# A change to a kernel

A Trainium2 kernel in raw Bass. Each change is traced through the code before it is run; then its result is given, and at the end why.

## The inputs

From the reference program:

~~~python
D_MODEL = 2048
BATCH = 1
SEQ = 128
DEPTH = 1
DEC_BATCH = 1
DEC_SEQ = 256
PAST_LEN = 128
GRID_W = 64
D_MIX = D_MODEL
GLA_WIDTH = D_MIX // 2
GLA_HEADS = 4
GLA_DV = GLA_WIDTH // GLA_HEADS
GLA_DK = GLA_DV // 2
GLA_KDIM = GLA_HEADS * GLA_DK
GLA_RANK = 16
GLA_TAU = 16.0
GLA_CHUNK = 64
HY_WIDTH = D_MIX - GLA_WIDTH
HY_ORDER = 2
HY_SHORT = 3
HY_BANDS = 16
HY_PE_DIM = 1 + 2 * HY_BANDS
HY_FILTER_HIDDEN = 64
HY_TARGET = 1e-2
HY_FAST_PCT = 0.3
HY_SLOW_PCT = 1.5
N_GROUPS = 4
EXP_PER_GROUP = 4
N_EXPERTS = N_GROUPS * EXP_PER_GROUP
TOP_K_IN_GROUP = 2
D_EXPERT = D_MODEL // 4
N_IN_COLS = 2 * GLA_KDIM + 2 * GLA_WIDTH + 2 * GLA_RANK + (HY_ORDER + 1) * HY_WIDTH
EPS = 1e-6
kernel_name = 'hybrid_gla_hyena_hmoe_diffusion_step'
~~~

The reference program's inputs, by name, type and shape:

~~~text
x_prompt: float32 [1, 128, 2048]
x_sample: float32 [1, 256, 2048]
c: float32 [1, 2048]
state_gla_fwd: float32 [1, 1, 4, 128, 256]
state_gla_bwd: float32 [1, 1, 4, 128, 256]
c_ctx: float32 [2048]
w_ada: float32 [1, 2048, 12288]
b_ada: float32 [1, 12288]
g_pre_mix: float32 [1, 2048]
g_post_mix: float32 [1, 2048]
g_pre_ffn: float32 [1, 2048]
g_post_ffn: float32 [1, 2048]
w_in: float32 [1, 2048, 6176]
w_dec_f: float32 [1, 16, 512]
b_dec_f: float32 [1, 512]
w_dec_b: float32 [1, 16, 512]
b_dec_b: float32 [1, 512]
g_gla: float32 [1, 256]
hy_conv_w: float32 [1, 3, 3072]
hy_conv_b: float32 [1, 3072]
hy_w1: float32 [1, 33, 64]
hy_b1: float32 [1, 64]
hy_w2: float32 [1, 64, 64]
hy_b2: float32 [1, 64]
hy_w3: float32 [1, 64, 4096]
hy_freq: float32 [1, 64]
hy_bias: float32 [1, 2, 1024]
g_hy: float32 [1, 1024]
w_out: float32 [1, 2048, 2048]
w_router_grp: float32 [1, 2048, 4]
b_router_grp: float32 [1, 4]
w_router_exp: float32 [1, 2048, 16]
b_router_exp: float32 [1, 16]
w_exp_gate: float32 [1, 16, 2048, 512]
w_exp_up: float32 [1, 16, 2048, 512]
w_exp_down: float32 [1, 16, 512, 2048]
~~~

## The kernel

This version passes the check below. Parts that the changes do not touch are left out, as marked.

~~~python
import math
from contextlib import ExitStack
import numpy as np
import concourse.bass as bass
from concourse import mybir
F32 = mybir.dt.float32
I32 = mybir.dt.int32
ALU = mybir.AluOpType
ACT = mybir.ActivationFunctionType
AX = mybir.AxisListType
P = 128
D = 2048
KT = D // P
SEQ, DEC = 128, 256
NT = (SEQ + DEC) // P
TOK = NT * P
COND = [0, 1, 1]
HEADS, DK, DV, CHUNK = 4, 128, 256, 64
NCH = TOK // CHUNK
# ... lines 20 to 23 left out
BANDS, HID = 16, 64
PE_DIM = 1 + 2 * BANDS
NG, EPG = 4, 4
NE = NG * EPG
DE = 512
EPS = 1e-6
NCOL = 512
COL_Q, COL_K, COL_V, COL_G = 0, 512, 1024, 2048
COL_LR, COL_HY = 3072, 3104
SLOT = 4096
RING = 3
BLK = 64
MAXB = NE + (2 * TOK - 2) // BLK
Y_ROWS = NE * BLK + 3 * DEC
NO_ROW = 4096
MAGIC = 1.5 * 2.0 ** 23
TWO_PI_HI = 6.28125
TWO_PI_LO = 2 * math.pi - TWO_PI_HI
PI_SAFE = 3.1415925
TILES = [[0], [1, 2]]
NROW = 6
COS, SIN, COS_ODD, SIN_ODD, BACK = 0, 1, 2, 3, 4
NTAB = 10
def shape_constants():
    ident = np.eye(P, dtype=np.float32)
    tri = np.triu(np.ones((P, P), np.float32), 1)
    sel = np.zeros((P, 2, P), np.float32)
    for j in range(4):
        for c in range(2):
            sel[32 * j + c, c] = 1
    total = np.zeros((P, 32), np.float32)
    for j in range(4):
        total[32 * j + np.arange(NG + NE), np.arange(NG + NE)] = 1
# ... lines 57 to 64 stand in the diff
    masks[:, 0] = same & (i[:, None] <= i[None, :])
    masks[:, 1] = same & (i[:, None] >= i[None, :])
    w = (i + 0.5) * np.pi / P
    even, odd = np.outer(i, w), np.outer(i + 0.5, w)
    ahead = [np.cos(even), np.sin(even), np.cos(odd), np.sin(odd)]
    back = [m.T / n for m, n in zip(ahead[:2] + ahead, (P, P, 2 * P, 2 * P, 2 * P, 2 * P))]
    dft = np.stack(ahead + back, 1)
    pe, decay = np.zeros((PE_DIM, TOK), np.float32), np.zeros((P, NT, HYW), np.float32)
    bands = np.linspace(1e-4, BANDS - 1, BANDS, dtype=np.float32).astype(np.float64)
    rate = np.abs(np.linspace(math.log(1e-2) / 1.5, math.log(1e-2) / 0.3, HYW, dtype=np.float32))
    for tiles in TILES:
        n = P * len(tiles)
        for a, t in enumerate(tiles):
            taps = (len(tiles) * i + a).astype(np.float64)
            ang = (2 * np.pi * taps / n)[:, None] * bands
            t01 = taps / (n - 1)
            pe[:, t * P:(t + 1) * P] = np.concatenate([t01[:, None], np.cos(ang), -np.sin(ang)], 1).T
            decay[:, t] = np.exp(-t01[:, None] * rate.astype(np.float64))
    return dict(k_base=base, k_masks=masks, k_dft=dft.astype(np.float32).reshape(P, -1), k_pe=pe, k_decay=decay)
N_ROWS = BLK + MAXB + 2 + TOK // BLK + MAXB + 1
class Engine:
    def __init__(self, eng, step_sem):
        self.e, self.step, self.n, self.last = eng, step_sem, {}, None
    def op(self, ins, sem=None):
        sem = self.step if sem is None else sem
        ins.then_inc(sem, 1)
        self.n[sem.name] = self.n.get(sem.name, 0) + 1
        self.last = (sem, self.n[sem.name])
    def sync(self):
        self.e.wait_ge(*self.last)
# ... lines 95 to 99 left out
AT_GAIN = AT_MOD + 6 * NCOL
# ... lines 101 to 103 left out
def build(nc, T):
    ctx = ExitStack()
    with ctx:
        def sb(name, shape, dt=F32):
            return ctx.enter_context(nc.sbuf_tensor("s_" + name, shape, dt))
        sems = {}
        def S(name):
            if name not in sems:
                sems[name] = ctx.enter_context(nc.semaphore(name))
            return sems[name]
        mem = sb("mem", [P, MEM])
        ring_mem = mem[:, 0:AT_ARENA]
        arena = mem[:, AT_ARENA:AT_HT]
# ... lines 117 to 123 stand in the diff
        attm = sb("attm", [P, 2, 2, P])
        sT = sb("sT", [P, KT, 32])
        modT = sb("modT", [P, 2, 2, KT])
        colA = sb("colA", [P, 50])
        colB = sb("colB", [P, 96])
        hdn = sb("hdn", [P, TOK])
        stat = sb("stat", [P, 64])
        decs = sb("decs", [P, 2, HEADS, NCH])
        one_col = sb("one_col", [P, 2, 32])
        slot_i = sb("slot_i", [P, 2, NT], I32)
        wpair = sb("wpair", [P, 2, NT])
# ... lines 135 to 140 stand in the diff
        sel = base[:, 2 * P:4 * P].rearrange("p (c m) -> p c m", c=2)
        total = base[:, 4 * P:4 * P + 32]
        at_row = 4 * P + 32
        pos_row = base[:, at_row:at_row + BLK]
        blk_row = base[:, at_row + BLK:at_row + BLK + MAXB + 2]
# ... lines 146 to 151 stand in the diff
            assert start + n <= ARENA, (start, n)
            v = arena[0:rows, start:start + n]
            if len(shape) == 1:
                return v
            names = "abcde"[:len(shape)]
            sizes = dict(zip(names, shape))
# ... lines 158 to 161 left out
        w1s = region(24576, HID, rows=PE_DIM)
        w2s = region(24640, 2 * HID, rows=HID)
        pe_sb = region(24768, TOK, rows=PE_DIM)
        ftmp = region(23552, 2, TOK)
        rowsA = region(25856, P, rows=50)
        rowsB = region(25984, P, rows=96)
# ... lines 168 to 193 left out
        def at(start, *shape, rows=P):
            v = mem[0:rows, start:start + int(np.prod(shape))]
# ... lines 196 to 198 left out
        br = mem[:, AT_GAIN + 512:AT_GAIN + 512 + NG + NE]
        rt_at = [AT_GAIN + 544]
        rT = region(23040, TOK)
        def small(*shape):
            v = at(rt_at[0], *shape)
            rt_at[0] += int(np.prod(shape))
            assert rt_at[0] <= MEM
            return v
        r_log, r_ex, r_grp = small(NT, NG + NE), small(2, NT, 4), small(NT, 4)
        r_t4, r_pri, r_oh = small(NT, 4), small(NT, 4), small(2, NT, 4)
        r_top, r_t1, r_pg, r_m2 = small(NT), small(NT), small(NT), small(NT)
        r_one, r_pair, r_slot = small(2, NT, NE), small(NT, NE), small(NT, NE)
# ... lines 211 to 216 stand in the diff
        def weights(e, j):
            i = (LOADS_A_EXPERT * e + j) % len(MOE_SLOTS)
            return mem[:, MOE_SLOTS[i]:MOE_SLOTS[i] + SLOT].rearrange("p (k n) -> p k n", k=8 if j < 4 else 2)
        hgT = at(43008, KT, BLK)
        heT = at(43008 + KT * BLK, 4, BLK)
        hg = at(AT_MOD, D, rows=BLK)
        he = at(AT_MOD + D, DE, rows=BLK)
        sg = at(AT_GAIN + 512, DE, rows=BLK)
        ysl = at(AT_GAIN + 1024, 2, NCOL)
        yga_at = [MOE_SLOTS[i] + o for i in (6, 7, 8) for o in (0, D)]
# ... lines 227 to 232 stand in the diff
        uses, used = {}, {b: [] for b in range(8)}
        def nth_read(reader, key):
            names = used[uses[key][0]]
            return sum(reader in uses[k][1] for k in names[:uses[key][2]])
        def wait_read(eng, reader, key):
            eng.wait_ge(S(f"free_{reader}{uses[key][0]}"), nth_read(reader, key))
        def take(pe, bank, key, readers=("dve",)):
            assert key not in uses, key
            if used[bank]:
                for r in uses[used[bank][-1]][1]:
                    wait_read(pe, r, used[bank][-1])
            uses[key] = (bank, readers, len(used[bank]) + 1)
            used[bank].append(key)
        def filled(key):
            return S(f"full{uses[key][0]}")
        def read(eng, key):
            bank, _, nth = uses[key]
            eng.wait_ge(S(f"full{bank}"), nth)
            return bank
        def freed(reader, key):
            return S(f"free_{reader}{uses[key][0]}")
# ... lines 254 to 256 left out
        def next_slot(pe, src):
            i = len(loads)
            slot = i % RING if i < KT else (i - KT + 1) % 2
            nth = 1 + sum(n == slot for n, _ in loads)
# ... lines 261 to 263 left out
        def slot_done(ins, key=None):
            if key is None:
                n = 1 + sum(s is S("ring_used") for s, _ in released)
                ins.then_inc(S("ring_used"), 1)
                released.append((S("ring_used"), n))
            else:
                ins.then_inc(filled(key), 1)
                released.append((filled(key), uses[key][2]))
# ... lines 272 to 280 left out
        CHUNKS, PIECES = 16, 4
# ... lines 282 to 289 left out
        def piece_src(n):
            q, a, b = chunk_place(n // PIECES)
            rows = n % PIECES * 4 * P
# ... lines 293 to 303 left out
        def wait_chunk_summed(eng, m):
            if m in CLOSING:
                bank, _, nth = uses[chunk_key(m)]
# ... lines 307 to 316 left out
        def _(pe):
            mm, tr = nc.tensor.matmul, nc.tensor.transpose
# ... lines 319 to 321 left out
            tr(ps[:, 5, 0:50], rowsA, ident[0:50, 0:50]).then_inc(filled("colA"), 1)
            pe.wait_ge(S("in_rowsB"), 32)
            take(pe, 4, "colB")
            tr(ps[:, 4, 0:96], rowsB, ident[0:96, 0:96]).then_inc(filled("colB"), 1)
            pe.wait_ge(S("in_mlp"), 16 * 9)
            take(pe, 3, "hid1")
            mm(ps[0:HID, 3, 0:TOK], w1s, pe_sb, start=True, stop=True).then_inc(filled("hid1"), 1)
            def ada_sum(m):
# ... lines 330 to 340 left out
                mi.then_inc(filled(key) if m in CLOSING else S("chunk_summed"), 1)
            ada_at = [0]
            def ada_step():
# ... lines 344 to 346 left out
                for n in range(8):
# ... lines 348 to 353 left out
                    if k == KT - 1 and n == 3:
                        m.then_inc(filled(key), 1)
                slot_done(m, key if k == KT - 1 else None)
            def x_turn(kt):
# ... lines 358 to 360 left out
                m.then_inc(filled(f"xT{kt}"), 1)
            pe.wait_ge(S("sT_ready"), 2)
            for k in range(KT):
                ada_step()
                if k == KT - 8:
                    pe.wait_ge(S("hid_ready"), 1)
                    take(pe, 3, "hid2")
                    mm(ps[:, 3, 0:TOK], w2s, ftmp[0:HID, 1, :], start=True, stop=True).then_inc(filled("hid2"), 1)
# ... lines 369 to 372 left out
            def mod_columns(q, bank):
# ... lines 374 to 376 left out
                m.then_inc(filled(f"modT{q}"), 1)
# ... lines 378 to 381 left out
            def project_half(key, kind, w, col0, kh, readers=("act",), between=None, banks=(0, 1, 2, 3)):
                n = 4 if kind == "fm" else NT
                v = next_slot(pe, w_block(w, kh * 8 * P, col0))
                for m_ in range(n):
# ... lines 386 to 400 left out
                    if kh == 1 and m_ < n - 1:
                        m.then_inc(filled(bk), 1)
# ... lines 403 to 415 left out
            m.then_inc(filled("lr"), 1)
            wait_read(pe, "act", "lr")
            pe.wait_ge(S("in_dec"), 128)
            for d in range(2):
                for h in range(HEADS):
                    take(pe, 4 + h % 2, f"la{d}{h}", ("act", "dve"))
                    mm(ps[:, 4 + h % 2, 0:TOK], wdec[:, d, h * DK:(h + 1) * DK], lrT,
                       start=True, stop=True).then_inc(filled(f"la{d}{h}"), 1)
# ... lines 424 to 426 left out
            for d in range(2):
                pe.wait_ge(S("ks_ready"), d + 1)
                for t in range(NT):
# ... lines 430 to 432 left out
                    m.then_inc(filled(f"ks{d}{t}"), 1)
            project("g0", "tm", w_in, COL_G)
            project("g1", "tm", w_in, COL_G + NCOL)
            def gla_updates(h):
                wait_read(pe, "act", "ks12")
                wait_read(pe, "act", "v1_2")
                for i in range(5):
                    for d in range(2):
# ... lines 441 to 445 left out
                        m.then_inc(filled(f"upd{h}{i}{d}"), 1)
            def gla_scores(h, t):
# ... lines 448 to 451 left out
                m.then_inc(filled(f"att{h}{t}"), 1)
            def gla_output(h, t):
# ... lines 454 to 467 left out
                m.then_inc(filled(f"o{h}{t}"), 1)
# ... lines 469 to 475 left out
            def hy_turn(hb, part):
                wait_read(pe, "dve", f"hy{hb}{part}_3")
                for t in range(NT):
# ... lines 479 to 483 left out
                    m.then_inc(filled(key), 1)
            def transform(src, table, key, bank, readers):
                take(pe, bank, key, readers)
                mm(ps[:, bank, :], dft[:, table, :], src, start=True, stop=True).then_inc(filled(key), 1)
            def filter_taps(ho):
# ... lines 489 to 491 left out
                for t in range(NT):
                    for d in range(2):
                        half, key = slice(HID * d, HID * (d + 1)), f"f{ho}{t}{d}"
                        take(pe, (7, 4, 5, 6, 7, 4)[2 * t + d], key)
                        mm(ps[:, uses[key][0], :], hdn[half, t * P:(t + 1) * P], w3[half, :], start=True,
                           stop=True).then_inc(filled(key), 1)
            def filter_norms(ho):
                pe.wait_ge(S("absf_ready"), NT * (ho + 1))
                for s, tiles in enumerate(TILES):
# ... lines 501 to 503 left out
                    m.then_inc(filled(f"norm{ho}{s}"), 1)
# ... lines 505 to 520 left out
            def conv_back(ho):
                for t in range(NT):
# ... lines 523 to 527 left out
                    m.then_inc(filled(f"c{ho}{t}"), 1)
# ... lines 529 to 544 left out
            def turn_y(g, banks):
                pe.wait_ge(*((S("ygla_ready"), NT * HEADS), (S("yhy_ready"), NT))[g])
                for kt in range(8):
# ... lines 548 to 554 left out
                    m.then_inc(filled(f"yT{g}{kt}"), 1)
# ... lines 556 to 574 left out
            for t in range(NT):
                pe.wait_ge(S("x2_scaled"), t + 1)
                for g in range(4):
# ... lines 578 to 582 left out
                    m.then_inc(filled(key), 1)
# ... lines 584 to 587 left out
            for k in range(KT):
                j = k % 4
                m = mm(ps[32 * j:32 * j + 32, 5, 0:TOK], wr[:, k, :], hT[:, k, :], start=(k < 4), stop=(k >= KT - 4),
                       skip_group_check=True)
            m.then_inc(filled("routerT"), 1)
            def turn_back(t):
                for g in range(4):
                    key, bank = f"h2{t}{g}", (0, 1, 2, 4)[g]
                    take(pe, bank, key, ("act",))
                    for i in range(4):
                        m = tr(ps[:, bank, i * P:(i + 1) * P], hT[:, 4 * g + i, t * P:(t + 1) * P], ident)
                    m.then_inc(filled(key), 1)
            turn_back(0)
            wait_read(pe, "act", "routerT")
            take(pe, 6, "router")
            for t in range(NT):
                m = mm(ps[:, 6, t * 32:t * 32 + 32], rT[:, t * P:(t + 1) * P], total, start=True, stop=True,
                       skip_group_check=True)
            m.then_inc(filled("router"), 1)
# ... lines 607 to 609 left out
            take(pe, 3, "rank")
            for t in range(NT):
                for s in range(t + 1):
                    mm(ps[:, 3, t * NE:(t + 1) * NE], tri if s == t else ones[:, :], r_pair[:, s, :], start=(s == 0),
                       stop=(s == t), skip_group_check=True)
            for s in range(NT):
                m = mm(ps[:, 3, NT * NE:(NT + 1) * NE], ones[:, :], r_pair[:, s, :], start=(s == 0),
                       stop=(s == NT - 1), skip_group_check=True)
            m.then_inc(filled("rank"), 1)
            def turn_rows():
                for i in range(2):
                    for q in range(8):
                        k = 8 * i + q
                        m = tr(ps[:, 2 + i, q * BLK:(q + 1) * BLK], hg[:, k:D:KT], ident[0:BLK, 0:BLK])
                    m.then_inc(S("x_turns"), 1)
            pe.wait_ge(S("slots_ready"), 1)
            take(pe, 7, "index")
            mm(ps[0:BLK, 7, 0:MAXB + 1], ones[:, 0:BLK], none_row, start=True, stop=False)
# ... lines 628 to 633 stand in the diff
            for j in range(LOADS_A_EXPERT):
                pe.sem_inc(S(f"used{j}"), 1)
            pe.sem_inc(S("x_turns"), 1)
            pe.wait_ge(S("x_gathered"), 16)
            turn_rows()
            def weights_in(e, j):
                i = LOADS_A_EXPERT * e + j
                pe.wait_ge(S(f"w{i % len(MOE_SLOTS)}"), 16 * (i // len(MOE_SLOTS) + 1))
            def expert_block(e, b):
                pe.wait_ge(S("he_ready"), b + 1)
                pe.wait_ge(S("x_turned"), b * 2 + 2)
                for kh in range(2):
                    for which in range(2):
                        weights_in(e, 2 * kh + which)
                    for k in range(8):
                        for which in range(2):
                            half = slice(BLK * which, BLK * (which + 1))
                            m = mm(ps[half, 0, :], hgT[:, kh * 8 + k, :], weights(e, 2 * kh + which)[:, k, :],
                                   start=(kh + k == 0), stop=(kh * 8 + k == KT - 1), skip_group_check=True)
                            if k == 7:
                                m.then_inc(S(f"used{2 * kh + which}"), 1)
                pe.wait_ge(S("x_gathered"), b * 16 + 32)
                pe.nop(nofuse=True)
                turn_rows()
                pe.wait_ge(S("he_ready"), b + 2)
                pe.nop(nofuse=True)
                for q in range(4):
                    m = tr(ps[:, 1, q * BLK:(q + 1) * BLK], he[:, q:DE:4], ident[0:BLK, 0:BLK])
                m.then_inc(S("he_turns"), 1)
                pe.wait_ge(S("he_turned"), b + 2)
                pe.wait_ge(S("y_read_act"), b + 1)
                pe.wait_ge(S("y_read_dve"), b + 1)
# ... lines 666 to 674 stand in the diff
            first = 0
            for e in range(NE):
                end = pe.value_load(tab_i[0:1, e:e + 1], min_val=1, max_val=MAXB)
                with pe.Fori(first, end) as b:
                    expert_block(e, b)
                first = end
            pe.wait_ge(S("y_read_act"), nblk + 1)
            pe.wait_ge(S("y_read_dve"), nblk + 1)
            pe.nop(nofuse=True)
            for c in range(2):
                for j in range(4):
                    key = f"gate1{j}{c}"
                    take(pe, 4 * c + j, key)
                    mm(ps[:, 4 * c + j, :], sel[32 * j:32 * j + 2, c, :], mod[32 * j:32 * j + 2, 5, :],
                       start=True, stop=True).then_inc(filled(key), 1)
        @block.sync
        def _(sp):
            sp.dma_start(rowsA[0:16, :], T["c_ctx"].rearrange("(k p) -> k p", p=P)).then_inc(S("in_rowsA"), 16)
            sp.dma_start(rowsA[16:32, :], T["c"][0].rearrange("(k p) -> k p", p=P)).then_inc(S("in_rowsA"), 16)
            sp.dma_start(rowsA[32:40, :], T["g_hy"][0].rearrange("(k p) -> k p", p=P)).then_inc(S("in_rowsA"), 16)
            sp.dma_start(rowsA[40:42, :], T["g_gla"][0].rearrange("(k p) -> k p", p=P)).then_inc(S("in_rowsA"), 16)
            sp.dma_start(rowsA[42:46, :], T["b_dec_f"][0].rearrange("(k p) -> k p", p=P)).then_inc(S("in_rowsA"), 16)
            sp.dma_start(rowsA[46:50, :], T["b_dec_b"][0].rearrange("(k p) -> k p", p=P)).then_inc(S("in_rowsA"), 16)
            sp.dma_start(base[:, :], T["k_base"]).then_inc(S("in_base"), 16)
# ... lines 699 to 740 left out
            sp.wait_ge(filled("router"), uses["router"][2])
# ... lines 742 to 761 left out
        def _(pool):
# ... lines 763 to 767 left out
            g.op(nc.gpsimd.memset(ones[:, :], 1.0))
# ... lines 769 to 777 left out
            bias = T["b_ada"][0].rearrange("(q j n) -> j q n", j=4, n=NCOL)
            for c in range(2):
                pool.dma_start(mod[c:P:32, :, :], bias).then_inc(S("in_rows"), 16)
            for i, name in enumerate(("g_pre_mix", "g_post_mix", "g_pre_ffn", "g_post_ffn")):
                for c in range(2):
                    pool.dma_start(gain[c:P:32, i, :], T[name].rearrange("a (j n) -> (a j) n", j=4)
# ... lines 784 to 787 left out
            for j in range(4):
                r = 32 * j
                pool.dma_start(wdec[r:r + RANK, 0, :], T["w_dec_f"][0]).then_inc(S("in_dec"), 16)
                pool.dma_start(wdec[r + RANK:r + 2 * RANK, 1, :], T["w_dec_b"][0]).then_inc(S("in_dec"), 16)
            pool.dma_start(masks[:, :, :], T["k_masks"]).then_inc(S("in_masks"), 16)
            w3v = T["hy_w3"][0].rearrange("h (d o c) -> h d o c", d=2, o=2)
# ... lines 794 to 799 left out
            for h in range(HEADS):
                if h == 0:
                    pool.wait_ge(S("ks_ready"), 2)
                else:
                    wait_read(pool, "dve", f"o{h - 1}2")
                for d, name in enumerate(("state_gla_fwd", "state_gla_bwd")):
                    pool.dma_start(Sst[:, d, 2, :], T[name][0, 0, h]).then_inc(S("in_s0"), 16)
                wait_read(pool, "dve", f"upd{h}11")
                for d, name in enumerate(("new_fwd", "new_bwd")):
# ... lines 809 to 815 stand in the diff
            pool.dma_start(dft, T["k_dft"].rearrange("p (i m) -> p i m", m=P)).then_inc(S("in_dft"), 16)
            for hb in range(2):
                for o in range(2):
                    ho = 2 * hb + o
                    cols = slice(hb * HALF, (hb + 1) * HALF)
                    if ho > 0:
                        pool.wait_ge(S("taps_read"), ho)
                        load_w3(hb, o)
                        if ho == 2:
                            pool.dma_start(decay, T["k_decay"][:, :, cols]).then_inc(S("in_decay"), 16)
                        pool.wait_ge(S("G_done"), ho)
                    pool.dma_start(biasr, T["hy_bias"][0, o:o + 1, cols].broadcast_to([P, HALF])).then_inc(S("in_bias"), 16)
# ... lines 828 to 842 left out
            wrg, wre = T["w_router_grp"][0], T["w_router_exp"][0]
            pool.dma_start(wr[:, :, 0:NG], wrg.rearrange("(k p) n -> p k n", p=P)).then_inc(S("in_router"), 16)
            pool.dma_start(wr[:, :, NG:NG + NE], wre.rearrange("(k p) n -> p k n", p=P)).then_inc(S("in_router"), 16)
            pool.dma_start(br[:, 0:NG], T["b_router_grp"].broadcast_to([P, NG])).then_inc(S("in_router"), 16)
            pool.dma_start(br[:, NG:NG + NE], T["b_router_exp"].broadcast_to([P, NE])).then_inc(S("in_router"), 16)
            pool.wait_ge(S("h_stored"), 16 * NT)
            pool.wait_ge(S("tables_ready"), 1)
            wait_read(pool, "dve", "index")
            nblk = pool.value_load(tab_i[0:1, NE - 1:NE], min_val=NE, max_val=MAXB)
            last = pool.value_load(tab_i[0:1, NE - 2:NE - 1], min_val=1, max_val=MAXB - 1)
            def fetch(b):
                pool.wait_ge(S("x_turns"), b * 2 + 1)
                pool.nop(nofuse=True)
                nc.gpsimd.tensor_copy(idx_now[:, :], idx_i[:, bass.ds(b, 1)]).then_inc(S("idx_in"), 1)
                pool.wait_ge(S("idx_in"), b + 1)
                pool.nop(nofuse=True)
                pool.indirect_dma_start(out=hg, out_offset=None, in_=h_dram,
                                        in_offset=bass.IndirectOffsetOnAxis(ap=idx_now[:, :], axis=0),
                                        bounds_check=TOK - 1, oob_is_err=False).then_inc(S("x_gathered"), 16)
            def gather_y(index, tiles):
                for t in tiles:
                    for r in range(2):
                        i = r * NT + t
                        pool.indirect_dma_start(out=yga[t][r], out_offset=None, in_=y_dram,
# ... lines 867 to 887 stand in the diff
        @block.scalar
        def _(act):
            a = Engine(act, S("act_step"))
            A = nc.scalar.activation
            def load(dst, src, sem):
                act.dma_start(dst, src).then_inc(S(sem), 16)
            load(rowsB[0:72, :], T["hy_conv_w"][0].rearrange("j (m p) -> (j m) p", p=P), "in_rowsB")
            load(rowsB[72:96, :], T["hy_conv_b"][0].rearrange("(m p) -> m p", p=P), "in_rowsB")
            b2, freq = T["hy_b2"].rearrange("a h -> h a"), T["hy_freq"].rearrange("a h -> h a")
            for dst, src in ((w1s, T["hy_w1"][0]), (w2s[:, 0:HID], T["hy_w2"][0]), (w2s[:, HID:2 * HID], T["hy_w2"][0]),
                             (pe_sb, T["k_pe"]), (fcol[0:HID, 0:1], T["hy_b1"].rearrange("a h -> h a")),
# ... lines 899 to 923 left out
            def h_columns(name):
                for kt in range(KT):
                    b = read(act, f"{name}{kt}")
# ... lines 927 to 970 left out
            for hb, part, ho in HYENA_BLOCKS:
# ... lines 972 to 976 left out
                for m_ in range(4):
                    key, c = f"hy{hb}{part}_{m_}", part * 8 + hb * 4 + m_
                    b = read(act, key)
                    a.op(A(hyT[:, m_, :], ps[:, b, 0:TOK], ACT.Identity, bias=colB[:, 72 + c:73 + c],
                           scale=colB[:, 24 + c:25 + c]), freed("act", key))
# ... lines 982 to 998 left out
            def y_columns(g):
                for kt in range(8):
                    key = f"yT{g}{kt}"
                    b = read(act, key)
                    c = 40 + kt % 2 if g == 0 else 32 + kt
                    a.op(A(hT[:, 8 * g + kt, :], ps[:, b, 0:TOK], ACT.Copy, scale=colA[:, c:c + 1]), freed("act", key))
# ... lines 1005 to 1010 left out
            def h_columns2(t):
                for g in (0, 2):
                    b = read(act, f"h2T{t}{g}")
                    for i in range(4):
                        kt = 4 * g + i
                        a.op(A(hT[:, kt, t * P:(t + 1) * P], ps[:, b, i * P:(i + 1) * P], ACT.Identity,
                               bias=modT[:, 0, COND[t], kt:kt + 1], scale=modT[:, 1, COND[t], kt:kt + 1]),
                             freed("act", f"h2T{t}{g}") if i == 3 else None)
# ... lines 1019 to 1026 stand in the diff
            for nb in range(4):
                for t in range(NT):
                    key = f"wo{nb}_{t}"
                    b = read(act, key)
# ... lines 1031 to 1036 stand in the diff
                    if nb == 3:
                        norm_tile(t)
            h_columns2(1)
            h_columns2(2)
            b = read(act, "routerT")
            a.op(A(rT, ps[:, b, 0:TOK], ACT.Copy), freed("act", "routerT"))
            def h_rows(t):
                for g in range(4):
                    b = read(act, f"h2{t}{g}")
                    a.op(A(h_tm[:, t, g * NCOL:(g + 1) * NCOL], ps[:, b, :], ACT.Copy), freed("act", f"h2{t}{g}"))
# ... lines 1047 to 1049 left out
            h_rows(1)
            h_rows(2)
            def turned(value):
                for i in range(2):
                    act.wait_ge(S("x_turns"), value + i)
                    A(hgT[:, 8 * i:8 * i + 8, :].rearrange("p k s -> p (k s)"), ps[:, 2 + i, :],
# ... lines 1056 to 1064 stand in the diff
                act.wait_ge(S("he_ready"), b + 1)
# ... lines 1066 to 1078 stand in the diff
            weigh(0)
            for t in range(NT):
                if t + 1 < NT:
                    weigh(t + 1)
                act.wait_ge(S("y_added"), t + 1)
                squares(yga[t][0], y_sb[:, 0, :], 32 + t)
# ... lines 1085 to 1087 left out
        def _(dve):
# ... lines 1089 to 1091 left out
            def inverse_roots(col, n):
                rms_n[0] += 1
                dve.wait_ge(S("rms"), rms_n[0])
                v.op(ve.reciprocal(stat[:, col:col + n], stat[:, col:col + n]))
                v.sync()
            v.op(ve.memset(stat[:, 62:63], EPS), S("eps_ready"))
            b = read(dve, "colA")
            v.op(ve.tensor_copy(colA[:, :], ps[:, b, 0:50]), freed("dve", "colA"))
            b = read(dve, "colB")
            v.op(ve.tensor_copy(colB[:, :], ps[:, b, 0:96]), freed("dve", "colB"))
            def sine_argument(key, bcol, n_rows):
                b = read(dve, key)
                u, n = ftmp[0:n_rows, 0, :], ftmp[0:n_rows, 1, :]
                v.op(ve.tensor_scalar(u, ps[0:n_rows, b, 0:TOK], fcol[0:n_rows, bcol:bcol + 1], fcol[0:n_rows, 2:3],
                                      ALU.add, ALU.mult),
                     freed("dve", key))
# ... lines 1108 to 1140 left out
            def ada_pieces(m, which):
# ... lines 1142 to 1144 left out
                for i in which:
                    n = PIECES * m + i
                    dve.wait_ge(S(f"piece{n % 2}"), 32 * (n // 2 + 1))
                    for k in range(4):
                        for c in range(2):
# ... lines 1150 to 1152 left out
                            else:
                                if c == 0:
                                    v.sync()
                                last = (k == 3 and c == 1)
# ... lines 1157 to 1159 left out
                if which[-1] == PIECES - 1:
                    dve.sem_inc(S("chunk_ready"), 1)
# ... lines 1162 to 1191 left out
            LAST = (CHUNK - 1, 0)
            chunks = lambda x: x.rearrange("p h (c s) -> p (h c) s", s=CHUNK)
            for d in range(2):
# ... lines 1195 to 1201 left out
                last = chunks(Bb[d])[:, :, LAST[d]:LAST[d] + 1].to_broadcast([P, HEADS * NCH, CHUNK])
# ... lines 1203 to 1219 left out
            def state_updates(h):
                for i in range(5):
# ... lines 1222 to 1225 left out
                    for d in range(2):
                        c, old, new = SCAN[d][i]
                        key = f"upd{h}{i}{d}"
                        upd, sem = ps[:, read(dve, key), 0:DV], freed("dve", key)
# ... lines 1230 to 1272 left out
            def filter_sums(ho, meanwhile):
# ... lines 1274 to 1280 left out
                dve.sem_inc(S("taps_read"), 1)
# ... lines 1282 to 1287 left out
                dve.wait_ge(filled(f"norm{ho}1"), uses[f"norm{ho}1"][2])
# ... lines 1289 to 1388 left out
            def h_columns2(t):
                for g in (1, 3):
                    b = read(dve, f"h2T{t}{g}")
                    for i in range(4):
                        kt = 4 * g + i
                        v.op(ve.tensor_scalar(hT[:, kt, t * P:(t + 1) * P], ps[:, b, i * P:(i + 1) * P],
                                              modT[:, 1, COND[t], kt:kt + 1], modT[:, 0, COND[t], kt:kt + 1],
                                              ALU.mult, ALU.add), freed("dve", f"h2T{t}{g}") if i == 3 else None)
# ... lines 1397 to 1413 left out
            for nb in range(4):
# ... lines 1415 to 1422 left out
                for t in range(NT):
                    b = read(dve, f"wo{nb}_{t}")
                    v.op(ve.tensor_tensor(y_sb[:, t, js], y_sb[:, t, js], ps[:, b, :], ALU.mult), freed("dve", f"wo{nb}_{t}"))
                    if nb == 3:
                        v.sync()
                        norm_tile(t)
            h_columns2(1)
            h_columns2(2)
            for i in range(4):
                v.op(ve.memset(r_pri[:, :, i:i + 1], float(4 - i)))
            b = read(dve, "router")
            lg = ps[:, b, 0:NT * 32].rearrange("p (t e) -> p t e", e=32)[:, :, 0:NG + NE]
            dve.wait_ge(S("in_router"), 64)
            def step(ins, sem=None):
                v.op(ins, sem)
                v.sync()
            def over(x, n):
                return x.unsqueeze(2).to_broadcast([P, NT, n])
            step(ve.tensor_tensor(r_log, lg, br.unsqueeze(1).to_broadcast([P, NT, NG + NE]), ALU.add), freed("dve", "router"))
            def first_largest(x, out, top):
                step(ve.tensor_reduce(top, x, AX.X, ALU.max))
                step(ve.tensor_tensor(r_t4, x, over(top, 4), ALU.is_equal))
                step(ve.tensor_tensor(r_t4, r_t4, r_pri, ALU.mult))
                step(ve.tensor_reduce(r_t1, r_t4, AX.X, ALU.max))
                step(ve.tensor_tensor(out, r_t4, over(r_t1, 4), ALU.is_equal))
            glog, elog = r_log[:, :, 0:NG], r_log[:, :, NG:NG + NE]
            first_largest(glog, r_grp, r_top)
            step(ve.tensor_tensor(r_ex[:, 0], glog, over(r_top, 4), ALU.subtract))
# ... lines 1451 to 1455 left out
            step(ve.tensor_reduce(r_ex[:, 1].rearrange("p t e -> p (t e)"), r_sel.rearrange("p t (e g) -> p (t e) g", g=NG),
                                  AX.X, ALU.add))
            step(ve.tensor_reduce(r_top, r_ex[:, 1], AX.X, ALU.max))
            step(ve.tensor_tensor(r_ex[:, 1], r_ex[:, 1], over(r_top, 4), ALU.subtract), S("exp_arg"))
            dve.wait_ge(S("exp_done"), 1)
            step(ve.tensor_reduce(r_pg, r_ex[:, 0], AX.X, ALU.add))
            step(ve.reciprocal(r_pg, r_pg))
            first_largest(r_ex[:, 1], r_oh[:, 0], r_top)
# ... lines 1464 to 1480 stand in the diff
                                  over_row.unsqueeze(1).to_broadcast([P, NE, TOK // BLK]), ALU.is_gt))
            step(ve.tensor_reduce(r_nb, r_cmp, AX.X, ALU.add))
            step(ve.tensor_tensor_scan(r_end, ones[:, 0:NE], r_nb, 0.0, ALU.mult, ALU.add))
            step(ve.tensor_tensor(r_first, r_end, r_nb, ALU.subtract))
            rank = ps[:, b, 0:NT * NE].rearrange("p (t e) -> p t e", e=NE)
            step(ve.scalar_tensor_tensor(out=r_slot, in0=r_first.unsqueeze(1).to_broadcast([P, NT, NE]), scalar=float(BLK),
                                         in1=rank, op0=ALU.mult, op1=ALU.add), freed("dve", "rank"))
# ... lines 1488 to 1490 left out
            step(ve.tensor_reduce(r_sl, r_one.rearrange("p r t e -> p (r t) e"), AX.X, ALU.add))
# ... lines 1492 to 1495 left out
            v.op(ve.tensor_tensor(r_blk, r_step[:, :, 0:MAXB + 1], r_step[:, :, 1:MAXB + 2], ALU.subtract))
            step(ve.scalar_tensor_tensor(out=r_pos, in0=r_n, scalar=-float(BLK), in1=r_sl, op0=ALU.mult, op1=ALU.add))
            for i in range(2 * NT):
                v.op(ve.tensor_scalar(r_tok[:, i, :], pos_row, r_pos[:, i:i + 1], tok_less[:, i % NT:i % NT + 1],
                                      ALU.is_equal, ALU.mult), S("slots_ready") if i == 2 * NT - 1 else None)
# ... lines 1501 to 1507 stand in the diff
            step(ve.tensor_tensor(r_pos, r_sl, r_n, ALU.add))
            v.op(ve.tensor_copy(early_i[:, :], r_pos))
            step(ve.tensor_tensor(r_n, r_sl, r_n, ALU.subtract))
            step(ve.tensor_scalar(r_n, r_n, float(NO_ROW), None, ALU.add))
            step(ve.tensor_copy(late_i[:, :], r_n), S("slots_split"))
            dve.wait_ge(S("tables_ready"), 1)
            nblk = dve.value_load(tab_i[0:1, NE - 1:NE], min_val=NE, max_val=MAXB)
            for name in ("he_ready", "he_turned", "y_read_dve"):
                dve.sem_inc(S(name), 1)
            with dve.Fori(0, nblk) as b:
                dve.wait_ge(S("used3"), b + 2)
                dve.wait_ge(S("sg_ready"), b + 1)
                ve.tensor_tensor(he, sg, ps[0:BLK, 0, :], ALU.mult).then_inc(S("he_ready"), 1)
# ... lines 1521 to 1529 stand in the diff
                y0, y1 = yga[t]
                dve.wait_ge(S(f"y_gathered{t}1"), 32 if t == 0 else 16)
                v.op(ve.scalar_tensor_tensor(out=y0, in0=y1, scalar=wpair[:, 1, t:t + 1], in1=y0, op0=ALU.mult,
                                             op1=ALU.add), S("y_added"))
                v.sync()
                if t < 2:
                    for j in range(4):
                        read(dve, f"gate1{j}{t}")
# ... lines 1538 to 1548 left out
_INS = ["x_prompt", "x_sample", "c", "state_gla_fwd", "state_gla_bwd", "c_ctx", "w_ada", "b_ada", "g_pre_mix",
# ... lines 1550 to 1552 left out
_OUTS = [("y_prompt", (1, SEQ, D)), ("y_sample", (1, DEC, D)), ("new_fwd", (1, 1, HEADS, DK, DV)),
         ("new_bwd", (1, 1, HEADS, DK, DV))]
def kernel(**inputs):
# ... lines 1556 to 1558 left out
    arrays = {name: np.ascontiguousarray(inputs[name]) for name in _INS}
    arrays.update(shape_constants())
    T = {name: nc.dram_tensor("in_" + name, a.shape, mybir.dt.from_np(a.dtype), kind="ExternalInput").ap()
         for name, a in arrays.items()}
    for name, shape in _OUTS:
        T[name] = nc.dram_tensor("out_" + name, shape, F32, kind="ExternalOutput").ap()
    build(nc, T)
    r = run_bass_kernel_spmd(nc, [{"in_" + name: a for name, a in arrays.items()}], core_ids=[0])
    return tuple(r.results[0]["out_" + name] for name, _ in _OUTS)
~~~

## The check

Each version is built for the chip and then run in the instruction-level simulator with its race detector on. The run must end, and the outputs must be finite and agree with the reference within bounds. A version can fail by a data race, a semaphore race, a deadlock, NaN or inf, wrong values, a read of memory that it has not written, or a refusal by the build. The simulator fills memory that was never written with NaN and refuses most reads of bytes that still belong to an earlier tile.

## Change 1, to the kernel above

~~~diff
--- before.py
+++ after.py
@@ -57,8 +57,11 @@
     rows = np.concatenate([np.arange(BLK) - BLK, BLK * np.arange(MAXB + 2), BLK * np.arange(TOK // BLK) + 0.5,
                            np.full(MAXB + 1, TOK / P)])
     rows[BLK + MAXB + 2] = -0.5
+    i_half = np.arange(P)[:, None]
     tokens = np.arange(P)[:, None] + P * np.arange(NT)[None, :] - TOK
-    base = np.concatenate([ident, tri, sel.reshape(P, 2 * P), total, np.tile(rows, (P, 1)), tokens], 1).astype(np.float32)
+    store = 2 * (i_half % BLK + BLK * np.arange(MAXB)[None, :]) + i_half // BLK
+    base = np.concatenate([ident, tri, sel.reshape(P, 2 * P), total, np.tile(rows, (P, 1)), tokens, store],
+                          1).astype(np.float32)
     masks = np.zeros((P, 2, P), np.int32)
     i = np.arange(P)
     same = (i[:, None] // CHUNK) == (i[None, :] // CHUNK)
@@ -117,7 +120,7 @@
         hT = mem[:, AT_HT:AT_MOD].rearrange("p (k t) -> p k t", k=KT)
         mod = mem[:, AT_MOD:AT_GAIN].rearrange("p (q n) -> p q n", q=6)
         gain = mem[:, AT_GAIN:MEM].rearrange("p (q n) -> p q n", q=4)
-        base = sb("base", [P, 4 * P + 32 + N_ROWS + NT])
+        base = sb("base", [P, 4 * P + 32 + N_ROWS + NT + MAXB])
         masks = sb("masks", [P, 2, P], I32)
         ones = sb("ones", [P, P])
         reset = sb("reset", [P, TOK])
@@ -135,6 +138,8 @@
         tab_i = sb("tab_i", [P, NE], I32)
         idx_i = sb("idx_i", [BLK, MAXB + 1], I32)
         idx_now = sb("idx_now", [BLK, 1], I32)
+        store_i = sb("store_i", [P, MAXB], I32)
+        store_now = sb("store_now", [P, 1], I32)
         early_i = sb("early_i", [P, 2 * NT], I32)
         late_i = sb("late_i", [P, 2 * NT], I32)
         ident, tri = base[:, 0:P], base[:, P:2 * P]
@@ -146,6 +151,7 @@
         over_row = base[:, at_row + BLK + MAXB + 2:at_row + BLK + MAXB + 2 + TOK // BLK]
         none_row = base[:, at_row + N_ROWS - MAXB - 1:at_row + N_ROWS]
         tok_less = base[:, at_row + N_ROWS:at_row + N_ROWS + NT]
+        store_row = base[:, at_row + N_ROWS + NT:at_row + N_ROWS + NT + MAXB]
         ps = ctx.enter_context(nc.psum_tensor("ps", [P, 8, NCOL], F32))
         def region(start, *shape, rows=P):
             n = int(np.prod(shape))
@@ -211,6 +217,7 @@
         r_nb, r_end, r_first, r_cmp = small(NE), small(NE), small(NE), small(NE, TOK // BLK)
         r_sl, r_n, r_pos = small(2 * NT), small(2 * NT), small(2 * NT)
         r_step, r_blk, r_tok = small(2 * NT, MAXB + 2), small(2 * NT, MAXB + 1), small(2 * NT, BLK)
+        r_store = small(MAXB)
         r_sel = at(rt_at[0], NT, EPG * NG)
         small(NT * EPG * NG)
         junk = region(25600, DV)
@@ -227,6 +234,7 @@
         yga = [[at(yga_at[2 * t + r], D) for r in range(2)] for t in range(NT)]
         h_dram = nc.dram_tensor("h_rows", [TOK, D], F32).ap()
         y_dram = nc.dram_tensor("y_slots", [Y_ROWS, D], F32).ap()
+        y_halves = y_dram.rearrange("r (c n) -> (r c) n", c=2)
         gate_dram = nc.dram_tensor("gate_rows", [2, D], F32).ap()
         x_rows = [T["x_prompt"][0], T["x_sample"][0, 0:P], T["x_sample"][0, P:2 * P]]
         out_rows = [T["y_prompt"][0], T["y_sample"][0, 0:P], T["y_sample"][0, P:2 * P]]
@@ -628,6 +636,11 @@
             for i in range(2 * NT):
                 m = mm(ps[0:BLK, 7, 0:MAXB + 1], r_tok[:, i, :], r_blk[:, i, :], start=False, stop=(i == 2 * NT - 1))
             m.then_inc(filled("index"), 1)
+            take(pe, 6, "index_low")
+            mm(ps[BLK:P, 6, 0:MAXB + 1], ones[:, 0:BLK], none_row, start=True, stop=False)
+            for i in range(2 * NT):
+                m = mm(ps[BLK:P, 6, 0:MAXB + 1], r_tok[:, i, :], r_blk[:, i, :], start=False, stop=(i == 2 * NT - 1))
+            m.then_inc(filled("index_low"), 1)
             wait_read(pe, "act", "h223")
             pe.wait_ge(S("tables_ready"), 1)
             nblk = pe.value_load(tab_i[0:1, NE - 1:NE], min_val=NE, max_val=MAXB)
@@ -666,9 +679,9 @@
                 for kh in range(2):
                     weights_in(e, 4 + kh)
                     for k in range(2):
-                        for n in range(4):
-                            half = slice(BLK * (n % 2), BLK * (n % 2 + 1))
-                            m = mm(ps[half, 4 + n // 2, :], heT[:, 2 * kh + k, :],
+                        for n in (0, 2, 1, 3):
+                            half = slice(BLK * (n // 2), BLK * (n // 2 + 1))
+                            m = mm(ps[half, 4 + n % 2, :], heT[:, 2 * kh + k, :],
                                    weights(e, 4 + kh)[:, k, n * NCOL:(n + 1) * NCOL],
                                    start=(kh + k == 0), stop=(kh + k == 2), skip_group_check=True)
                     m.then_inc(S(f"used{4 + kh}"), 1)
@@ -809,7 +822,7 @@
                     pool.dma_start(T[name][0, 0, h], Sst[:, d, 1, :]).then_inc(S("state_out"), 16)
             for i in range(3):
                 rows = slice((NE * BLK) + i * DEC, (NE * BLK) + (i + 1) * DEC)
-                pool.dma_start(y_dram[rows, :], T["x_sample"][0]).then_inc(S("y_filled"), 16)
+                pool.dma_start(y_dram[rows, :], T["x_sample"][0]).then_inc(S("y_stored"), 16)
             wait_read(pool, "dve", "o32")
             wait_read(pool, "act", "o32")
             pool.dma_start(decay, T["k_decay"][:, :, 0:HALF]).then_inc(S("in_decay"), 16)
@@ -867,21 +880,38 @@
                                                 in_offset=bass.IndirectOffsetOnAxis(ap=index[:, i:i + 1], axis=0),
                                                 bounds_check=Y_ROWS - 1, oob_is_err=False
                                                 ).then_inc(S(f"y_gathered{t}{r}"), 16)
-            with pool.Fori(0, nblk) as b:
+            def store(b):
+                nc.gpsimd.tensor_copy(store_now[:, :], store_i[:, bass.ds(b, 1)]).then_inc(S("store_in"), 1)
+                pool.wait_ge(S("store_in"), b + 1)
+                pool.nop(nofuse=True)
+                pool.wait_ge(S("y_read_act"), b + 2)
+                pool.nop(nofuse=True)
+                pool.wait_ge(S("y_read_dve"), b + 2)
+                pool.nop(nofuse=True)
+                pool.indirect_dma_start(out=y_halves, out_offset=bass.IndirectOffsetOnAxis(ap=store_now[:, :], axis=0),
+                                        in_=ysl.rearrange("p a n -> p (a n)"), in_offset=None,
+                                        bounds_check=2 * Y_ROWS - 1, oob_is_err=False).then_inc(S("y_stored"), 16)
+            with pool.Fori(0, 2) as b:
                 fetch(b)
+            pool.wait_ge(S("store_rows"), 1)
+            with pool.Fori(0, nblk - 2) as b:
+                fetch(b + 2)
+                store(b)
             pool.wait_ge(S("in_gate"), 16 * NT)
             pool.wait_ge(S("x_gathered"), nblk * 16)
             pool.nop(nofuse=True)
             pool.dma_start(gate_dram[1:2, 0:1], gate_dram[0:1, 0:1]).then_inc(S("x_gathered"), 16)
-            pool.wait_ge(S("y_stored"), last * 32 + 1)
+            store(nblk - 2)
+            pool.wait_ge(S("y_stored"), last * 16 + 48)
             pool.nop(nofuse=True)
             pool.wait_ge(S("slots_split"), 1)
             i = LOADS_A_EXPERT * NE - 1
             pool.wait_ge(S(f"w{i % len(MOE_SLOTS)}"), 16 * (i // len(MOE_SLOTS) + 1))
             gather_y(early_i, range(1))
+            store(nblk - 1)
             for r in range(2):
                 pool.wait_ge(S(f"y_gathered0{r}"), 16)
-            pool.wait_ge(S("y_stored"), nblk * 32 + 1)
+            pool.wait_ge(S("y_stored"), nblk * 16 + 48)
             pool.nop(nofuse=True)
             gather_y(late_i, range(1))
             gather_y(slot_i.rearrange("p r t -> p (r t)"), range(1, NT))
@@ -1019,8 +1049,6 @@
             def norm_tile(t):
                 act.wait_ge(S("squares_summed"), t + 1)
                 roots(24 + t, 1, D)
-                if t == 2:
-                    h_columns2(0)
                 act.wait_ge(S("x2_ready"), t + 1)
                 squares(x_sb[:, t, :], h_tm[:, t, :], 28 + t)
                 roots(28 + t, 1, D)
@@ -1031,6 +1059,8 @@
                     wait_read(act, "dve", key)
                     if (nb, t) == (0, 0):
                         a.sync()
+                    if (nb, t) == (3, 2):
+                        h_columns2(0)
                     c = 36 + 4 * t + nb
                     a.op(A(h_tm[:, t, nb * NCOL:(nb + 1) * NCOL], ps[:, b, :], ACT.Square,
                            accum_out=stat[:, c:c + 1]), freed("act", key))
@@ -1056,9 +1086,7 @@
                       ACT.Copy).then_inc(S("x_turned"), 1)
             act.wait_ge(S("tables_ready"), 1)
             nblk = act.value_load(tab_i[0:1, NE - 1:NE], min_val=NE, max_val=MAXB)
-            act.wait_ge(S("y_filled"), 16 * 3)
             act.sem_inc(S("y_read_act"), 1)
-            act.sem_inc(S("y_stored"), 1)
             turned(2)
             with act.Fori(0, nblk) as b:
                 act.wait_ge(S("used3"), b + 2)
@@ -1066,13 +1094,8 @@
                 A(sg, ps[BLK:2 * BLK, 0, :], ACT.Silu).then_inc(S("sg_ready"), 1)
                 turned(b * 2 + 4)
                 act.wait_ge(S("used5"), b + 2)
-                act.wait_ge(S("y_stored"), b * 32 + 1)
+                act.wait_ge(S("y_stored"), b * 16 + 48)
                 A(ysl[:, 0, :], ps[:, 4, :], ACT.Copy).then_inc(S("y_read_act"), 1)
-                act.wait_ge(S("y_read_act"), b + 2)
-                act.wait_ge(S("y_read_dve"), b + 2)
-                rows = y_dram[bass.ds(b * BLK, BLK), :].rearrange("r (a c n) -> r a c n", a=2, c=2)
-                for c in range(2):
-                    act.dma_start(rows[:, :, c, :], ysl[c * BLK:(c + 1) * BLK, :, :]).then_inc(S("y_stored"), 16)
             def weigh(t):
                 act.wait_ge(S(f"y_gathered{t}0"), 32 if t == 0 else 16)
                 a.op(A(yga[t][0], yga[t][0], ACT.Copy, scale=wpair[:, 0, t:t + 1]), S("y_weighed"))
@@ -1464,17 +1487,17 @@
             step(ve.scalar_tensor_tensor(out=r_ex[:, 0], in0=r_oh[:, 0], scalar=-2.0, in1=r_ex[:, 1], op0=ALU.mult,
                                          op1=ALU.add))
             first_largest(r_ex[:, 0], r_oh[:, 1], r_m2)
-            step(ve.tensor_tensor(r_t1, r_m2, r_top, ALU.add))
-            step(ve.reciprocal(r_t1, r_t1))
-            step(ve.tensor_tensor(r_pg, r_pg, r_t1, ALU.mult))
-            step(ve.tensor_tensor(wpair[:, 0, :], r_pg, r_top, ALU.mult))
-            step(ve.tensor_tensor(wpair[:, 1, :], r_pg, r_m2, ALU.mult))
             for r in range(2):
                 for g in range(NG):
                     gg = r_grp[:, :, g:g + 1].to_broadcast([P, NT, EPG])
                     v.op(ve.tensor_tensor(r_one[:, r, :, g * EPG:(g + 1) * EPG], r_oh[:, r], gg, ALU.mult))
             v.sync()
             step(ve.tensor_tensor(r_pair, r_one[:, 0], r_one[:, 1], ALU.add), S("pairs_ready"))
+            step(ve.tensor_tensor(r_t1, r_m2, r_top, ALU.add))
+            step(ve.reciprocal(r_t1, r_t1))
+            step(ve.tensor_tensor(r_pg, r_pg, r_t1, ALU.mult))
+            step(ve.tensor_tensor(wpair[:, 0, :], r_pg, r_top, ALU.mult))
+            step(ve.tensor_tensor(wpair[:, 1, :], r_pg, r_m2, ALU.mult))
             b = read(dve, "rank")
             count = ps[:, b, NT * NE:(NT + 1) * NE]
             step(ve.tensor_tensor(r_cmp, count.unsqueeze(2).to_broadcast([P, NE, TOK // BLK]),
@@ -1501,7 +1524,13 @@
             v.op(ve.tensor_copy(tab_i[:, :], r_end), S("tables_ready"))
             v.op(ve.tensor_copy(slot_i.rearrange("p r t -> p (r t)"), r_sl))
             b = read(dve, "index")
-            v.op(ve.tensor_copy(idx_i[:, :], ps[0:BLK, b, 0:MAXB + 1]), freed("dve", "index"))
+            v.op(ve.tensor_copy(idx_i[:, :], ps[0:BLK, b, 0:MAXB + 1]))
+            v.op(ve.tensor_scalar(r_store[0:BLK, :], ps[0:BLK, b, 0:MAXB], float(TOK), 2.0 * NO_ROW, ALU.is_ge, ALU.mult),
+                 freed("dve", "index"))
+            b = read(dve, "index_low")
+            step(ve.tensor_scalar(r_store[BLK:P, :], ps[BLK:P, b, 0:MAXB], float(TOK), 2.0 * NO_ROW, ALU.is_ge, ALU.mult),
+                 freed("dve", "index_low"))
+            v.op(ve.tensor_tensor(store_i[:, :], r_store, store_row, ALU.add), S("store_rows"))
             v.op(ve.tensor_scalar(r_first[:, 0:1], r_end[:, NE - 2:NE - 1], float(BLK), None, ALU.mult))
             v.sync()
             step(ve.tensor_scalar(r_n, r_sl, r_first[:, 0:1], float(NO_ROW), ALU.is_ge, ALU.mult))
@@ -1521,9 +1550,9 @@
                 dve.wait_ge(S("he_turns"), b + 1)
                 ve.tensor_copy(heT.rearrange("p k s -> p (k s)"), ps[:, 1, 0:4 * BLK]).then_inc(S("he_turned"), 1)
                 dve.wait_ge(S("used5"), b + 2)
-                dve.wait_ge(S("y_stored"), b * 32 + 1)
+                dve.wait_ge(S("y_stored"), b * 16 + 48)
                 ve.tensor_copy(ysl[:, 1, :], ps[:, 5, :]).then_inc(S("y_read_dve"), 1)
-            dve.wait_ge(S("y_stored"), nblk * 32 + 1)
+            dve.wait_ge(S("y_stored"), nblk * 16 + 48)
             dve.nop(nofuse=True)
             def combine(t):
                 dve.wait_ge(S("y_weighed"), t + 1)
~~~

### Trace

1. Hunks in order.
- `shape_constants`: new table `store`, [128, MAXB], appended to `base`; `base` grows by MAXB columns.
- New SBUF tensors `store_i` [P, MAXB] and `store_now` [P, 1], int32; view `store_row`; `r_store = small(MAXB)` placed before `r_sel`.
- `y_halves`: `y_dram` viewed as 2·Y_ROWS rows of 1024.
- TensorE: new group `index_low` in bank 6, partitions 64 to 127; down-projection order (0, 2, 1, 3), bank `4 + n % 2`, half `n // 2`.
- GpSimd: the three fills of `y_dram` increment `y_stored`, not `y_filled`; new `store(b)` scatter with `store_in`, `store_rows`; the fetch loop is split; `y_stored` waits change.
- ScalarE: `h_columns2(0)` moves before the Square of `wo3_2`; the `y_filled` wait, the `y_stored` increment of 1, two `y_read` waits and the two store DMAs go.
- VectorE: five `wpair` steps move after `pairs_ready`; `r_store` and `store_i` are built; `y_stored` waits become `b * 16 + 48`.

2. Constants. MAXB = 16 + 766 // 64 = 27. Y_ROWS = 1024 + 768 = 1792, so `y_halves` has 3584 rows. The largest `store` is 2·(63 + 64·26) + 1 = 3455, inside 3583. Adding `2.0 * NO_ROW` = 8192 puts an entry beyond `bounds_check`, and `oob_is_err=False` lets it drop. `r_store` adds 108 bytes a partition under `assert rt_at[0] <= MEM`; MEM is left out.

3. Layout. Column block n goes to bank `4 + n % 2`, half `n // 2`. Partitions 0 to 63 hold n = 0 in `ysl[:, 0]` and n = 1 in `ysl[:, 1]`, columns 0 to 1023. Partitions 64 to 127 hold n = 2, 3, columns 1024 to 2047. Partition p goes to half-row 2·(p % 64 + 64b) + p // 64, which matches. The indices within one scatter are unique. Each bank and half still carries one accumulation group, with `start` on `kh + k == 0`.

4. `index_low`. `take(pe, 6, "index_low")` waits for the VectorE release of the previous printed user `router`, given on the `r_log` step long before. The two halves of `r_store` read banks 7 and 6 after `read(dve, ...)`. The `step` on the second half waits on `free_dve6`, which covers the writer directly before the `store_i` add. Does the first half, signalled on `free_dve7`, need its own wait? It does not: the second half comes after it on the same queue and is waited on, and that wait covers the first half too. Both inputs of the add start at partition 0.

The release of `index` moves to the later instruction, so `wait_read(pool, "dve", "index")` now follows the `idx_i` copy by one instruction on the same queue. The count that `index` adds to `free_dve7` stays one.

5. Empty slots. `none_row` is TOK / P = 3, summed over 128 partitions: 384 = TOK. A filled slot adds token − 384 and lands below 384. So `is_ge` TOK marks only empty slots, which are skipped; `slot_i` names filled slots only. Every row gathered was stored.

6. Counting `y_stored`. The fills give 48. Store b brings it to 48 + 16(b + 1). ScalarE and VectorE at block b wait for `b * 16 + 48` before overwriting `ysl`: b = 0 needs 48, the fills; b = 1 needs 64, store 0; b = nblk − 1 needs store nblk − 2. Can another increment meet such a wait? Store b waits for `y_read_act` and `y_read_dve` at b + 2, the copies of block b, which come after the waits for store b − 1. Store 0 therefore issues only after the count stood at 48, so no fill is in flight beside a store, and at most one store is in flight. The old chain through `y_filled` is kept by the same 48, which orders fills before scatters into rows 1024 and up.

7. The GpSimd loop, for deadlock. fetch(0) needs `x_turns` 1, from `pe.sem_inc`; fetch(1) needs 3, after the first `turn_rows`. Trip 0 runs fetch(2), needing 5, given by `turn_rows` in block 0 after `x_gathered` 32, which fetch(1) supplies. Then store(0) needs block 0's copies, which need `used5` at 2 and `y_stored` 48 only. Trip 1: fetch(3) needs 7, from block 1 after fetch(2); block 1's `turn_rows` precedes its `y_read` waits at 2, met without any store. Store(1) needs `y_stored` 64, from store(0), already issued. The last trip, b = nblk − 3, fetches nblk − 1. nblk ≥ 16, so the trip count is positive. `store_rows` comes before VectorE enters its loop and needs `index` and `index_low`, which TensorE issues before its `tables_ready` wait.

8. The tail. Block nblk − 1 waits for `x_gathered` at (nblk + 1)·16; the dummy DMA supplies it before store(nblk − 2). The wait `last * 16 + 48` asks for stores 0 to last − 1. If `last` can equal nblk, this wait would need store(nblk − 1), issued later. `over_row[0]` is set to −0.5 by `rows[BLK + MAXB + 2] = -0.5`, so every expert has at least one block and last ≤ nblk − 1, covered by store(nblk − 2). If last is smaller, the wait is met earlier by a value that only store last − 1 can complete, by step 6.

9. Early gather against the scatter. `gather_y(early_i, ...)` reads `y_dram` while store(nblk − 2) or store(nblk − 1) may write it. Early indices name slots below last·64; later slots get +4096 and fall out of bounds. Stores still in flight have b ≥ last and write rows from last·64 up. The bytes are disjoint. The late gathers follow `nblk * 16 + 48`.

10. `store_now` reuse. store(b) overwrites `store_now` with no direct wait on scatter b − 1, which reads it. In the loop, fetch(b + 2) first waits for `x_turns` 2b + 5, from block b's `turn_rows`. That follows block b − 1's matmuls but not store(b − 1): TensorE block b waits for `y_read` at b + 1 only after `turn_rows`, and those copies wait only for store b − 2. The later waits at b + 2, which do imply store b − 1 complete, stand after the copy. So no semaphore orders the copy after scatter b − 1's completion. By contrast `idx_now` is protected: `x_turns` 2b + 1 follows TensorE's wait on `x_gathered` for the previous fetch. In the tail, store(nblk − 2) follows only `in_gate` and `x_gathered` waits, which also say nothing of store nblk − 3. The Trainium skill, "DMA: Bandwidth & Descriptors", states that GpSimd cores build the descriptors of such a DMA, and that the ordering an author has is the completion semaphore; when the index operand counts as read it does not say. The printed lines show a write to an operand of a DMA whose completion has not been waited on, first at store(1).

11. Moved `h_columns2(0)`. It now runs after `wait_read(act, "dve", "wo3_2")`, so VectorE has read `wo3_2`, which TensorE filled after its last printed-key projection group; `hT` overwrites follow that. It needs `h2T00`, from TensorE after `x2_scaled` 1, which rests on `norm_tile(0)`, done on both engines earlier. Whether the `h2T0*` banks collide with the unreleased `wo3_2` bank depends on lines 578 to 582, which are left out.

12. Moved `wpair` steps. They read `r_m2`, `r_top`, `r_pg` and write `r_t1`; the `r_one` and `r_pair` instructions touch none of these. ScalarE reads `wpair` after the gathers, which follow `slots_split`.

13. Weighing. Layout, counts and liveness close. The one open place is step 10: the copy into `store_now` in store(1) is not ordered after scatter 0, and the waits that would order it come one instruction later. This recurs on every trip. The forecast is a data race on `store_now`, with some doubt because the timing of the index read is not stated.

Verdict before the run: it fails with a data race (chance of passing: 42 in 100).

### Result

The version failed with a data race.

~~~text
RaceCondition: Single-core race (core 0)
WRITE(s_store_now) without proper synchronization with prior op READ(s_store_now) that updates y_stored to 64, but this WRITE only waited on y_stored >= 48.
Prior Instruction I-5101 :  PL DMACopy out=[dt.float32@y_slots_set:[[1024, 3584], [1, 1024]]] in=[dt.float32@s_mem_set+48640:[[49664, 128], [1, 1024]], dt.int32@s_store_now_set:[[1, 128], [1, 1]], R[Pool_val_3583_5099]] queue=qPoolDynamic mode=Copy oob_is_err=False cce_op=AluOpType.bypass single_packet=False ant_dge_precooked=False  update:S[y_stored]+=16
Current Instruction I-5086 :  PL TensorCopy out=[dt.int32@s_store_now_set:[[1, 128], [1, 1]]] in=[dt.int32@s_store_i_set:R[Pool_tmp_5089][[27, 128], [1, 1]]]  update:S[store_in]++1
~~~

## Why change 1 failed

Another version passed the same check. Against the failing version (the hunks that bear on the fault; 6 others are left out):

~~~diff
--- before.py
+++ after.py
@@ -880,13 +881,13 @@
                                                 in_offset=bass.IndirectOffsetOnAxis(ap=index[:, i:i + 1], axis=0),
                                                 bounds_check=Y_ROWS - 1, oob_is_err=False
                                                 ).then_inc(S(f"y_gathered{t}{r}"), 16)
-            def store(b):
-                nc.gpsimd.tensor_copy(store_now[:, :], store_i[:, bass.ds(b, 1)]).then_inc(S("store_in"), 1)
-                pool.wait_ge(S("store_in"), b + 1)
+            def store(i):
+                pool.wait_ge(S("y_read_act"), i)
                 pool.nop(nofuse=True)
-                pool.wait_ge(S("y_read_act"), b + 2)
+                pool.wait_ge(S("y_read_dve"), i)
                 pool.nop(nofuse=True)
-                pool.wait_ge(S("y_read_dve"), b + 2)
+                nc.gpsimd.tensor_copy(store_now[:, :], store_i[:, bass.ds(i, 1)]).then_inc(S("store_in"), 1)
+                pool.wait_ge(S("store_in"), i + 1)
                 pool.nop(nofuse=True)
                 pool.indirect_dma_start(out=y_halves, out_offset=bass.IndirectOffsetOnAxis(ap=store_now[:, :], axis=0),
                                         in_=ysl.rearrange("p a n -> p (a n)"), in_offset=None,
@@ -894,24 +895,26 @@
             with pool.Fori(0, 2) as b:
                 fetch(b)
             pool.wait_ge(S("store_rows"), 1)
-            with pool.Fori(0, nblk - 2) as b:
-                fetch(b + 2)
+            for _ in range(2):
+                pool.sem_inc(S("store_in"), 1)
+            with pool.Fori(2, nblk) as b:
+                fetch(b)
                 store(b)
             pool.wait_ge(S("in_gate"), 16 * NT)
             pool.wait_ge(S("x_gathered"), nblk * 16)
             pool.nop(nofuse=True)
             pool.dma_start(gate_dram[1:2, 0:1], gate_dram[0:1, 0:1]).then_inc(S("x_gathered"), 16)
-            store(nblk - 2)
-            pool.wait_ge(S("y_stored"), last * 16 + 48)
+            store(nblk)
+            pool.wait_ge(S("y_stored"), last * 16 + 16 * FILLS)
             pool.nop(nofuse=True)
             pool.wait_ge(S("slots_split"), 1)
             i = LOADS_A_EXPERT * NE - 1
             pool.wait_ge(S(f"w{i % len(MOE_SLOTS)}"), 16 * (i // len(MOE_SLOTS) + 1))
             gather_y(early_i, range(1))
-            store(nblk - 1)
+            store(nblk + 1)
             for r in range(2):
                 pool.wait_ge(S(f"y_gathered0{r}"), 16)
-            pool.wait_ge(S("y_stored"), nblk * 16 + 48)
+            pool.wait_ge(S("y_stored"), nblk * 16 + 16 * FILLS)
             pool.nop(nofuse=True)
             gather_y(late_i, range(1))
             gather_y(slot_i.rearrange("p r t -> p (r t)"), range(1, NT))
~~~

`store(b)` opens with `nc.gpsimd.tensor_copy(store_now[:, :], ...)` and only afterwards waits for `y_read_act` and `y_read_dve` at `b + 2`. The scatter reads `store_now` as its index operand.

The fills bring `y_stored` to 48, and scatter 0 (I-5101) brings it to 64. The copy of store(1) (I-5086) stands behind store(0)'s waits for `y_read_*` at 2. Those are block 0's `ysl` copies, which waited for `0 * 16 + 48`. fetch(3)'s wait on `x_turns` 7 adds nothing newer. Hence "only waited on y_stored >= 48".

The rule comes from the message: a DMA's index operand counts as read until its completion increment. `idx_now` escapes because `x_turns` follows TensorE's wait on `x_gathered`.

The repair puts both `y_read` waits ahead of the copy, with callers passing `i` = block + 2. For block b, `y_read_act` at b + 2 is ScalarE's `ysl` copy of that block, which waited on `y_stored` for scatter b − 1. The copy is now ordered after that completion, so this is a cure.

Harm on a chip is unsettled (not run). The Trainium skill, "GPSIMD Engine Reference", states that a pair of Q7 cores builds the descriptors and that consecutive Pool instructions are no barrier between cores. When the indices are read, it does not say.

The trace in hindsight. Step 10 decided it, naming the buffer, the pair and store(1) as the first case; 48 and 64 from step 6 match the message.

Step 13 slips twice. "This recurs on every trip": trip 0 has no earlier scatter, so it begins at trip 1. "one instruction later": a `store_in` wait and a `nop` stand between the copy and the `y_read_act` wait.

The doubt about the index read is settled for the checker, which holds it open until `y_stored` rises, and not for the chip. Steps 2 and 11 rested on left-out lines (MEM, the `h2T` banks); this version built, so the MEM assert held, and its run got past `h_columns2(0)` to the expert loop. Whether the passing version keeps those edits is not shown, since six of its hunks are left out. No second fault was named.

To carry over. Where a loop refills one small index buffer for an indirect DMA, check that the refill stands after a wait that implies the previous DMA's completion count; a wait placed between the refill and the next DMA does not protect the buffer.
